# A change to a kernel

A Trainium2 kernel in raw Bass. Each change is traced through the code before it is run; then its result is given, and at the end why.

## The inputs

From the reference program:

~~~python
D_MODEL = 1024
BATCH = 1
SEQ = 256
DEPTH = 2
DEC_BATCH = 8
DEC_SEQ = 4
PAST_LEN = 1024
PAGE_SIZE = 128
C_CONV = 512
CONV_W = 31
N_HEADS = 8
N_KV = 2
HG = N_HEADS // N_KV
HEAD_DIM = 64
CMP_LEN = 32
CMP_STRIDE = 16
CMP_HID = 64
SLC_BLK = 64
N_SEL = 16
WINDOW = 512
ROPE_THETA = 10000.0
WIN_QBLK = 128
SLC_QBLK = 64
D_FF = ((-(-8 * D_MODEL // 3) + 255) // 256) * 256
ALPHA = (2.0 * DEPTH) ** 0.25
BETA = (8.0 * DEPTH) ** -0.25
LN_EPS = 1e-5
MASK_VALUE = -1e30
FORCE_SCORE = 1e4
KV_W = N_KV * HEAD_DIM
SPLIT_SIZES = (C_CONV, C_CONV, N_HEADS * HEAD_DIM, KV_W, KV_W, KV_W, KV_W, KV_W, KV_W, 3 * N_HEADS, D_MODEL, D_MODEL)
D_IN = sum(SPLIT_SIZES)
SCALE = HEAD_DIM ** -0.5
kernel_name = 'hybrid_conformer_nsa_decode_step'
~~~

The reference program's inputs, by name, type and shape:

~~~text
x_prompt: float32 [1, 256, 1024]
x_sample: float32 [8, 4, 1024]
cache_cmp_k: float32 [2, 80, 128, 2, 64]
cache_cmp_v: float32 [2, 80, 128, 2, 64]
cache_slc_k: float32 [2, 80, 128, 2, 64]
cache_slc_v: float32 [2, 80, 128, 2, 64]
state_win_k: float32 [2, 8, 512, 2, 64]
state_win_v: float32 [2, 8, 512, 2, 64]
state_conv: float32 [2, 8, 30, 512]
page_table: int32 [8, 8]
w_in: float32 [2, 1024, 4376]
cmp_pe_k: float32 [2, 32, 64]
cmp_w1_k: float32 [2, 32, 64, 64]
cmp_w2_k: float32 [2, 64, 64]
cmp_pe_v: float32 [2, 32, 64]
cmp_w1_v: float32 [2, 32, 64, 64]
cmp_w2_v: float32 [2, 64, 64]
conv_w: float32 [2, 31, 512]
conv_b: float32 [2, 512]
conv_ln_g: float32 [2, 512]
conv_ln_b: float32 [2, 512]
w_conv_out: float32 [2, 512, 1024]
w_attn_out: float32 [2, 512, 1024]
w_o: float32 [2, 1024, 1024]
ln1_g: float32 [2, 1024]
ln1_b: float32 [2, 1024]
w_gate: float32 [2, 1024, 2816]
w_up: float32 [2, 1024, 2816]
w_down: float32 [2, 2816, 1024]
ln2_g: float32 [2, 1024]
ln2_b: float32 [2, 1024]
~~~

## The kernel

This version passes the check below. Parts that the changes do not touch are left out, as marked.

~~~python
from contextlib import ExitStack
import numpy as np
import concourse.bass as bass
from concourse import mybir
F32 = mybir.dt.float32
F32R = mybir.dt.float32r
I32 = mybir.dt.int32
ALU = mybir.AluOpType
ACT = mybir.ActivationFunctionType
AX = mybir.AxisListType.X
P = 128
DEPTH, D_MODEL, SEQ, DEC_B, DEC_T = 2, 1024, 256, 8, 4
TOK = SEQ + DEC_B * DEC_T
NEW = DEC_B * DEC_T
PAST, PAGE, POOL = 1024, 128, 80
C_CONV, CONV_W = 512, 31
N_HEADS, N_KV, HD = 8, 2, 64
HG = N_HEADS // N_KV
CMP_LEN, STRIDE, SLC_BLK, WINDOW = 32, 16, 64, 512
D_FF = 2816
ALPHA = (2.0 * DEPTH) ** 0.25
EPS = 1e-5
# ... lines 23 to 25 left out
KD = D_MODEL // P
KC = C_CONV // P
KF = D_FF // P
# ... lines 29 to 33 left out
CH_IN = 8 + 6 + 4 + 16
CH_MIX = KD
CH_WO = KD
CH_GU = 2 * KF
CH_DOWN = KF
CHUNKS = CH_IN + CH_MIX + CH_WO + CH_GU + CH_DOWN
O_MIX = CH_IN
O_WO = O_MIX + 2 * KD
O_GU = O_WO + KD
O_DOWN = O_GU + 2 * KF
OUTS = O_DOWN + KD
SLOTS = 3
PAIRS = 3
AHEAD = SLOTS + PAIRS
EARLY = 18
FIRST_GU = CH_IN + CH_MIX + CH_WO
# ... lines 50 to 106 left out
def decoder_kernel(nc, xT, consts, page_table, weights, small, w1, w2, cmp_pages, slc_pages, win, past_u,
                   yT, kv_out, p_conv_out, s_conv_out, win_out):
    with ExitStack() as ctx:
        def tile(name, *free):
            return ctx.enter_context(nc.sbuf_tensor(name, [P] + list(free), F32))
        class Signal:
            def __init__(self, name, per_layer, unit=1, ahead=True):
                self.ahead = ahead
                self.sem, self.per_layer, self.unit, self.name = ctx.enter_context(nc.semaphore(name)), per_layer, unit, name
                self.count = 0
            def __call__(self, layer, k):
                assert (-self.per_layer if self.ahead else 0) < k <= self.per_layer, (self.name, k)
                return self.sem, layer * (self.per_layer * self.unit) + (self.per_layer * self.ahead + k) * self.unit
            def up(self, instruction):
                self.count += 1
                instruction.then_inc(self.sem, self.unit)
                return self.count
            def begin(self, eng):
                eng.sem_inc(self.sem, self.per_layer * self.unit)
            def end(self):
                assert self.count == self.per_layer, (self.name, self.count, self.per_layer)
        x_hi = ctx.enter_context(nc.sbuf_tensor("x_hi", [P, KD, TOK], F32R))
        x_lo = ctx.enter_context(nc.sbuf_tensor("x_lo", [P, KD, TOK], F32R))
        res = tile("res", KD * TOK)
        sq = tile("sq", KD * TOK)
# ... lines 132 to 135 left out
        conv = hid[:, 2 * KD * TOK:2 * KD * TOK + KC * TOK].rearrange("p (k t) -> p k t", k=KC)
        hid_hi = nc.alloc_sbuf_tensor_at("hid_hi", [P, KF, TOK], F32R, offset=hid_at)
        resv = res[:, :].rearrange("p (k t) -> p k t", k=KD)
        sqv = sq[:, :].rearrange("p (k t) -> p k t", k=KD)
# ... lines 140 to 146 left out
        nsa_hi = ctx.enter_context(nc.sbuf_tensor("nsa_hi", [P, KD, 24], F32R))
# ... lines 148 to 151 left out
        sig_u = tile("sig_u", 2, TOK)
# ... lines 153 to 166 left out
        xc = sq[:, 576:1088].rearrange("p (a s n) -> p a s n", a=2, s=8)
        h1 = res[:, 0:1040].rearrange("p (s c g b n) -> p s c g b n", s=2, c=2, g=2, b=2)
        hg = res[:, 1040:2064].rearrange("p (s c g b n) -> p s c g b n", s=2, c=2, g=2, b=2)
        hs = sq[:, 1152:1664].rearrange("p (c g b n) -> p c g b n", c=2, g=2, b=2)
        gel = sq[:, 1664:2176].rearrange("p (c g b n) -> p c g b n", c=2, g=2, b=2)
        h_bias = tile("h_bias", 2)
        gates_f = res[:, 0:TOK]
        gates = tile("gates", 3, 24)
# ... lines 175 to 185 stand in the diff
        w2_sb = tile("w2_sb", 2, 64)
        wch = tile("wch", SLOTS, 8, P)
        w_hi = ctx.enter_context(nc.sbuf_tensor("w_hi", [P, PAIRS, 8, P], F32R))
        w_lo = ctx.enter_context(nc.sbuf_tensor("w_lo", [P, PAIRS, 8, P], F32R))
        tap_s = res[:, KD * TOK - KC * NEW:].rearrange("p (c b t) -> p c b t", c=KC, b=DEC_B)
        hid_lo = nc.alloc_sbuf_tensor_at("hid_lo", [P, KF, TOK], F32R, offset=nc.sbuf_base + 4 * 2 * PAGES * 2 * P)
# ... lines 192 to 194 left out
        bank = [ctx.enter_context(nc.psum_tensor("proj%d" % i, [P, 512], F32)) for i in range(2)]
        ps_s = ctx.enter_context(nc.psum_tensor("ps_s", [P, 2, 512], F32))
        ps_w = ctx.enter_context(nc.psum_tensor("ps_w", [P, 512], F32))
        ps_t = ctx.enter_context(nc.psum_tensor("ps_t", [P, 2, 512], F32))
        ps_o = ctx.enter_context(nc.psum_tensor("ps_o", [P, 512], F32))
# ... lines 200 to 206 stand in the diff
            return sm[:, SMALL[name]]
        conv_w = s("conv_w").rearrange("p (c w) -> p c w", c=KC)
        nsa = s("nsa").rearrange("p (c w) -> p c w", c=KD)
        w1_sb = gate_b.rearrange("p k t -> p (k t)")[:, 0:2 * KD * P].rearrange("p (a c w) -> p a c w", a=2, c=KD)
# ... lines 211 to 213 left out
        chunk_in = [Signal("chunk_in%d" % i, slot_loads(i, CHUNKS, SLOTS), 16) for i in range(SLOTS)]
# ... lines 215 to 221 left out
        out_done = Signal("out_done", OUTS)
        down_used = Signal("down_used", CH_DOWN - sum((8 * m + 8) % KF == 0 for m in range(CH_DOWN)))
        gates_done = Signal("gates_done", 1)
        gates_turned = Signal("gates_turned", 1)
        turned = Signal("turned", 6)
        gout_turned = Signal("gout_turned", 2)
        v_turned = Signal("v_turned", 2)
# ... lines 229 to 235 stand in the diff
        gsum_done = Signal("gsum_done", 2)
        gt_done = Signal("gt_done", 2)
        gpv_done = Signal("gpv_done", 2)
        us_done = Signal("us_done", 8)
        ut_done = Signal("ut_done", 8)
        upv_done = Signal("upv_done", 8)
        out_read = [Signal("out_read%d" % i, OUTS // 2) for i in range(2)]
        ACT_ORDER, DVE_ORDER, POOL_ORDER = 256, 512, 64
        act_order = Signal("act_order", ACT_ORDER)
        gates_act = Signal("gates_act", 1)
        conv_hi_ready = Signal("conv_hi_ready", 1)
        attn_hi_ready = Signal("attn_hi_ready", 2)
        hid_hi_ready = Signal("hid_hi_ready", KF)
        gates_read = Signal("gates_read", 1)
        xc_ready = Signal("xc_ready", 1)
        hi_ready = Signal("hi_ready", CHUNKS)
        bias_half = Signal("bias_half", 1)
        x_hi_ready = Signal("x_hi_ready", 3 * KD)
        v_ready = Signal("v_ready", 2)
        h1_ready = Signal("h1_ready", 5)
# ... lines 256 to 262 stand in the diff
        gwin_ready = Signal("gwin_ready", 2)
        gexp2 = Signal("gexp2", 2)
        gpt_act = Signal("gpt_act", 2)
        uexp = Signal("uexp", 8)
        upt_ready = Signal("upt_ready", 8)
        ax_ready = Signal("ax_ready", 2)
        x_ready = Signal("x_ready", 2 * KD)
        ffn_tanh = Signal("ffn_tanh", KF)
        dve_order = Signal("dve_order", DVE_ORDER)
        conv_ready = Signal("conv_ready", 1)
        roped = Signal("roped", 6)
        qs_ready = Signal("qs_ready", 1)
# ... lines 275 to 282 stand in the diff
        x_sum = Signal("x_sum", 1)
        hid_lo_ready = Signal("hid_lo_ready", KF)
        conv_lo_ready = Signal("conv_lo_ready", 1)
        attn_lo_ready = Signal("attn_lo_ready", 2)
        pool_order = Signal("pool_order", POOL_ORDER)
        lo_ready = Signal("lo_ready", CHUNKS)
        conv_s_ready = Signal("conv_s_ready", 1)
        conv_act = Signal("conv_act", 1)
# ... lines 291 to 471 left out
                def do(i):
                    pool.wait_ge(*pool_order(layer, pool_order.up(i)))
# ... lines 474 to 488 left out
        def _(pe):
# ... lines 490 to 495 left out
            def start_out(layer, o):
                assert o == state["out"]
                state["out"] += 1
                pe.wait_ge(*out_read[o % 2](layer, o // 2))
                return bank[o % 2][:, 0:TOK]
            def project_x(layer, o, j, first):
                ps = start_out(layer, o)
                pe.wait_ge(*lo_ready(layer, j + 1))
                hi, lo = w_hi[:, j % PAIRS], w_lo[:, j % PAIRS]
                for kb in range(KD):
                    if first is not None:
                        pe.wait_ge(*x_lo_ready(layer, first + kb + 1))
                    mm(ps, hi[:, kb], x_hi[:, kb], start=kb == 0, stop=False)
                    mm(ps, lo[:, kb], x_hi[:, kb], start=False, stop=False)
                    last = mm(ps, hi[:, kb], x_lo[:, kb], start=False, stop=kb == KD - 1)
                out_done.up(last)
            def down(layer, n):
                ps = start_out(layer, O_DOWN + n)
                for kb in range(KF):
                    if n == 0:
                        pe.wait_ge(*hid_lo_ready(layer, kb + 1))
                    blk = n * KF + kb
                    j = CHUNKS - CH_DOWN + blk // 8
                    if blk % 8 == 0 or kb == 0:
                        pe.wait_ge(*lo_ready(layer, j + 1))
                    hi, lo = w_hi[:, j % PAIRS, blk % 8], w_lo[:, j % PAIRS, blk % 8]
                    mm(ps, hi, hid_hi[:, kb], start=kb == 0, stop=False)
                    mm(ps, lo, hid_hi[:, kb], start=False, stop=False)
                    last = mm(ps, hi, hid_lo[:, kb], start=False, stop=kb == KF - 1)
                    if blk % 8 == 7 and kb < KF - 1:
                        down_used.up(last)
                out_done.up(last)
            def branch_out(layer, n):
                src_hi, src_lo = (conv_hi, conv_lo) if n < KD else (attn_hi, attn_lo)
                ps = start_out(layer, O_MIX + n)
                j = CH_IN + n // 2
                pe.wait_ge(*lo_ready(layer, j + 1))
                for kb in range(4):
                    if n == KD and kb in (0, 3):
                        pe.wait_ge(*attn_lo_ready(layer, 1 + kb // 3))
                    hi, lo = w_hi[:, j % PAIRS, 4 * (n % 2) + kb], w_lo[:, j % PAIRS, 4 * (n % 2) + kb]
                    mm(ps, hi, src_hi[:, kb], start=kb == 0, stop=False)
                    mm(ps, lo, src_hi[:, kb], start=False, stop=False)
                    last = mm(ps, hi, src_lo[:, kb], start=False, stop=kb == 3)
                out_done.up(last)
            def fill(layer):
                o = state["out"]
                if o < CH_IN:
                    project_x(layer, o, o, None)
                else:
# ... lines 546 to 557 stand in the diff
                    pe.wait_ge(*hs_ready(layer, 4))
                    for c in range(2):
                        for sp_ in range(8):
                            last = mm(ps_w[:, 32 * c:32 * c + 32], w1_sb[:, c, sp_], xc[:, c, sp_], start=sp_ == 0, stop=sp_ == 7)
                else:
# ... lines 563 to 567 left out
                    else:
                        pe.wait_ge(*hs_ready(layer, i - 1))
                    ps = (ps_t[:, 0], ps_w)[i % 2]
                    for c in range(2):
                        for sp_ in range(8):
                            moving = pg[:, slot, :, c * P + sp_ * 16:c * P + sp_ * 16 + 16]
                            last = mm(ps[:, 256 * c:256 * c + 256], w1_sb[:, c, sp_], moving, start=sp_ == 0, stop=sp_ == 7)
                h_done.up(last)
            def second(layer, i):
                pe.wait_ge(*hg_ready(layer, i + 1))
                pe.wait_ge(*cmp_ready(layer, i))
                g = hg[0:64, i % 2]
                pe.wait_ge(*gates_read(layer, 1))
                pe.sem_inc(carrier_pe, 1)
                if i == 4:
# ... lines 583 to 586 left out
                    last = mm(ps_o[0:32, 64:128], hv[:, 0:32], w2_sb[0:64, 1], start=True, stop=True)
                else:
                    for gg in range(2):
                        mm(ps_o[64 * gg:64 * gg + 64, 0:P], w2_sb[0:64, 0], g[:, 0, gg], start=True, stop=True)
                    for b in range(2):
                        for gg in range(2):
                            last = mm(ps_o[0:64, P + (2 * b + gg) * 64:P + (2 * b + gg) * 64 + 64], g[:, 1, gg, b],
# ... lines 594 to 638 left out
            def group_scores(layer, gr):
# ... lines 640 to 660 left out
                for b in range(4):
                    last = mm(ps_w[32 * b:32 * b + 32, :], qs_rot[:, 4 * gr + b], wn[:, b, 0:WINDOW], start=True, stop=True)
# ... lines 663 to 675 left out
            def group_values(layer, gr):
# ... lines 677 to 680 left out
                for i in range(13):
                    for b in range(4):
                        slot, first = pages_of(gr, b)
# ... lines 684 to 689 left out
                        last = mm(ps_o[32 * b:32 * b + 32, 0:P], sq[:, i * P + 32 * b:i * P + 32 * b + 32], v, start=i == 0, stop=i == 12)
                gpv_done.up(last)
            def group_turn(layer, gr):
                pe.wait_ge(*gcopy_ready(layer, gr + 1))
# ... lines 694 to 701 stand in the diff
                    dst = ps_o[0:24, 0:TOK]
                    mm(dst, nsa_hi[:, kb], x_hi[:, kb], start=kb == 0, stop=False)
                    mm(dst, nsa_lo[:, kb], x_hi[:, kb], start=False, stop=False)
                    last = mm(dst, nsa_hi[:, kb], x_lo[:, kb], start=False, stop=kb == KD - 1)
                gates_done.up(last)
# ... lines 707 to 709 left out
                pe.wait_ge(*gates_act(layer, 1))
                for t, end in enumerate((P, 2 * P, TOK)):
                    last = pe.transpose(ps_s[:, 0, 24 * t:24 * t + 24], gates_f[0:24, end - P:end], k("ident")[0:24, 0:24])
# ... lines 713 to 715 left out
                for c in range(2):
                    for sp_ in range(8):
                        last = mm(ps_g[:, 2 * c:2 * c + 2], w1_sb[:, c, sp_], pe_emb[c][:, sp_], start=sp_ == 0, stop=sp_ == 7)
# ... lines 719 to 724 left out
                for i in range(6):
                    if i == 0:
                        pe.wait_ge(*out_read[0](layer, 9))
                        pe.wait_ge(*out_read[1](layer, 9))
                    if i == 2:
                        pe.wait_ge(*bias_ready(layer, 1))
                    if i >= 3:
                        pe.wait_ge(*roped(layer, i - 2))
                    src = k_raw[:, i] if i < 2 else q_raw[:, i - 2]
                    turned.up(mm(turn_ps[i][:, 0:TOK], k("turn"), src, start=True, stop=True))
                pe.wait_ge(*roped(layer, 4))
                for br, src in enumerate((VSL, VWI)):
                    for t in range(HALF):
                        last = pe.transpose(ps_s[:, 0, (2 * br + t) * P:(2 * br + t) * P + P], kv[:, src, t * P:t * P + P], k("ident"))
                v_turned.up(last)
                pe.wait_ge(*roped(layer, 5))
                pe.transpose(ps_s[0:32, 1, 0:P], kv[:, VWI, SEQ:TOK], k("ident"))
                v_turned.up(pe.transpose(ps_s[0:32, 1, P:2 * P], kv[:, VSL, SEQ:TOK], k("ident")))
                compress(layer, 3)
                second(layer, 2)
                fill(layer)
                second(layer, 3)
                compress(layer, 4)
# ... lines 748 to 757 stand in the diff
                spread_done.up(last)
                pe.wait_ge(*qs_ready(layer, 1))
                steps = {"g": (group_scores, group_transpose, group_values), "u": (unit_scores, unit_transpose, unit_values)}
                group_scores(layer, 0)
                for at, (kind, n) in enumerate(JOBS):
# ... lines 763 to 774 left out
                        steps[next_kind][0](layer, m)
                    for _f in range(fills[2]):
                        fill(layer)
# ... lines 778 to 804 stand in the diff
            act.wait_ge(x_in, 16)
            now = {}
            for c in range(KD):
                nc.scalar.activation(x_hi[:, c], resv[:, c], ACT.Copy).then_inc(first_hi, 1)
            def high_part(layer, n):
                user, back = before(n, CHUNKS, PAIRS)
                act.wait_ge(*chunk_in[n % SLOTS](layer, n // SLOTS + 1))
                signal, count = last_use(user)
                act.wait_ge(*signal(layer, count - back * signal.per_layer))
                hi_ready.up(nc.scalar.activation(w_hi[:, n % PAIRS].rearrange("p k n -> p (k n)"),
                                                 wch[:, n % SLOTS].rearrange("p k n -> p (k n)"), ACT.Copy))
            def do(out, in_, func, sig=None, wait=True, **kw):
                i = nc.scalar.activation(out, in_, func, **kw)
                sig = sig or act_order
                n = sig.up(i)
                if wait:
                    act.wait_ge(*sig(now["layer"], n))
            def read_out(o, out, func, wait=False, **kw):
                act.wait_ge(*out_done(now["layer"], o + 1))
                i = nc.scalar.activation(out, bank[o % 2][:, 0:TOK], func, **kw)
                i.then_inc(out_read[o % 2].sem, 1)
            def h1_copy(layer, i):
                act.wait_ge(*h_done(layer, i + 1))
                act.wait_ge(*hs_ready(layer, i - 1))
# ... lines 829 to 831 left out
                ps = (ps_t[:, 0], ps_w)[i % 2]
                for g in range(2):
# ... lines 834 to 836 left out
                    for c in range(2):
                        do(dst[:, c], src[:, c], ACT.Copy, h1_ready if g and c else None, wait=g and c)
            def gelu_act(layer, i):
# ... lines 840 to 842 left out
                act.wait_ge(*hs_ready(layer, i + 1))
                do(gf, hsf, ACT.Square, hsq_ready)
                act.wait_ge(*hin_ready(layer, i + 1))
                do(gf, gf, ACT.Tanh, hth_ready, scale=GELU_C)
            def second_out(layer, i):
                act.wait_ge(*w2_done(layer, i + 1))
                if i == 4:
                    act.wait_ge(*us_done(layer, 0))
                    act.wait_ge(*upv_done(layer, 0))
                    for g in range(2):
                        do(kp_cmp[64 * g:64 * g + 64, 16 * g:16 * g + 16], ps_o[64 * g:64 * g + 64, 0:16], ACT.Copy, scale=0.5, wait=False)
                    do(vp_cmp[0:32].rearrange("p (g d) -> p g d", g=2)[:, 0], ps_o[0:32, 64:128], ACT.Copy,
                       scale=k("own_kv")[0:32, 0:1])
                    do(vp_cmp[0:32].rearrange("p (g d) -> p g d", g=2)[:, 1], ps_o[0:32, 64:128], ACT.Copy,
                       scale=k("own_kv")[0:32, 1:2])
                    do(vp_cmp[0:32], vp_cmp[0:32], ACT.Copy, cmp_ready, scale=0.5)
                    return
                b = 2 * i
                do(k_cmp[:, b:b + 2], ps_o[:, 0:P].rearrange("p (b n) -> p b n", b=2), ACT.Copy, scale=0.5, wait=False)
# ... lines 862 to 875 stand in the diff
                base = (u % 2) * 1056
                pr = res[:, base:base + 1024].rearrange("p (a n) -> p a n", a=4)
                pc = res[:, base + 1024:base + 1056].rearrange("p (a n) -> p a n", a=2)
                if part == 0:
                    act.wait_ge(*uneg(layer, u + 1))
                    for a in range(6):
                        v = pr[:, a, 0:n] if a < 4 else pc[:, a - 4]
                        do(v, v, ACT.Exp, uexp if a == 5 else None, wait=False, bias=top[:, a:a + 1], accum_out=total[:, a:a + 1])
# ... lines 884 to 893 left out
            def group_act(layer, gr, part):
# ... lines 895 to 900 left out
                elif part == 1:
                    act.wait_ge(*gneg2(layer, gr + 1))
                    v = res[:, C_NS:C_END]
                    do(v, v, ACT.Exp, wait=False, bias=top[:, 1:2], accum_out=total[:, 1:2])
# ... lines 905 to 915 left out
            with layers(act) as layer:
# ... lines 917 to 949 left out
                act.wait_ge(*bias_ready(layer, 1))
# ... lines 951 to 953 left out
                act.wait_ge(*out_read[0](layer, 5))
                act.wait_ge(*out_read[1](layer, 5))
                for c in range(2):
                    for g in range(2):
                        for par in range(2):
                            src = kv[64 * g:64 * g + 64, KCR + c, 0:SEQ].rearrange("p (n s q) -> p q s n", q=2, s=8)[:, par]
                            last = c and g and par
                            do(xc[64 * par:64 * par + 64, c, :, 16 * g:16 * g + 16], src, ACT.Copy, xc_ready if last else None, wait=False)
# ... lines 962 to 964 left out
                do(v_tok[:].rearrange("p a b n -> p (a b n)"), ps_s[:, 0], ACT.Copy, v_ready, wait=False)
# ... lines 966 to 970 left out
                act.wait_ge(*roped(layer, 2))
# ... lines 972 to 976 left out
                fill_out()
                second_out(layer, 3)
                h1_copy(layer, 4)
# ... lines 980 to 990 stand in the diff
                    do(conv[:, c], conv[:, c], ACT.Identity, scale=half_gb[:, c:c + 1], bias=half_gb[:, KC + c:KC + c + 1], wait=c == KC - 1)
                do(sq[:, 0:KC * TOK], conv.rearrange("p k t -> p (k t)"), ACT.Tanh, swish_ready)
                def window_out(gr):
# ... lines 994 to 999 left out
                act.wait_ge(*conv_act(layer, 1))
                do(conv_hi[:].rearrange("p k t -> p (k t)"), sq[:, 0:KC * TOK], ACT.Copy, conv_hi_ready)
                for at, (kind, n) in enumerate(JOBS):
# ... lines 1003 to 1022 left out
                    if (kind, n) in (("u", 5), ("u", 7)):
                        blocks = slice(0, 3) if n == 5 else slice(3, 4)
                        act.wait_ge(*uo_ready(layer, n + 1))
                        do(attn_hi[:, blocks], attn[:, blocks], ACT.Copy, attn_hi_ready, wait=False)
                for which in range(2):
                    if which == 0:
                        act.wait_ge(*x_sum(layer, 1))
                        do(res[:], res[:], ACT.Copy, ax_ready, scale=ALPHA)
                        for c in range(KD):
                            act.wait_ge(*mixed_ready(layer, c + 1))
# ... lines 1033 to 1040 stand in the diff
                            if i >= 2:
                                act.wait_ge(*out_read[0](layer, O_GU // 2 + i - 1))
                            do(act_t[:, i % 2], bank[0][:, 0:TOK], ACT.Tanh, ffn_tanh, wait=False, scale=0.5)
                            high_part(layer, FIRST_GU + 2 * i + PAIRS)
                            high_part(layer, FIRST_GU + 2 * i + PAIRS + 1)
                            act.wait_ge(*out_read[1](layer, O_GU // 2 + i + 1))
                            do(hid_hi[:, i], act_g[:, i % 2], ACT.Copy, hid_hi_ready, wait=False)
# ... lines 1048 to 1070 stand in the diff
            for sig in owned:
                sig.end()
# ... lines 1073 to 1079 stand in the diff
            for c in range(KD):
                dve.wait_ge(first_hi, c + 1)
                v.tensor_tensor(x_lo[:, c], resv[:, c], x_hi[:, c].bitcast(F32), ALU.subtract).then_inc(first_lo, 1)
            dve.wait_ge(zeroed, 1)
            now = {}
            def do(i, sig=None, wait=True):
                sig = sig or dve_order
                n = sig.up(i)
                if wait:
                    dve.wait_ge(*sig(now["layer"], n))
            def read_out(o, i, wait=True):
                i.then_inc(out_read[o % 2].sem, 1)
                if wait:
                    dve.wait_ge(*out_read[o % 2](now["layer"], o // 2 + 1))
            def convolve(n):
                for _ in range(n):
                    c, tap = next(now["taps"])
                    out, in_ = conv[:, c, 0:SEQ], u_p[:, c, tap:tap + SEQ]
                    if tap:
                        dve.wait_ge(*dve_order(now["layer"], now["tap_at"][c]))
# ... lines 1100 to 1107 left out
            def compress_dve(layer, i, fill=0):
# ... lines 1109 to 1121 left out
                else:
                    ps = (ps_t[:, 0], ps_w)[i % 2]
# ... lines 1124 to 1135 left out
                dve.wait_ge(*hsq_ready(layer, i + 1))
                do(v.tensor_scalar(gf, gf, 0.044715, 1.0, ALU.mult, ALU.add))
                do(v.tensor_tensor(gf, gf, hsf, ALU.mult), hin_ready)
                convolve(fill - fill // 2)
                dve.wait_ge(*hth_ready(layer, i + 1))
                dve.wait_ge(*w2_done(layer, i - 1))
                if i == 4:
                    for c in range(2):
                        at = 256 * c
                        do(v.scalar_tensor_tensor(out=hgf[:, at:at + 32], in0=gf[:, 32 * c:32 * c + 32], scalar=1.0,
# ... lines 1146 to 1164 stand in the diff
                base = (u % 2) * 1056
                pr = res[:, base:base + 1024].rearrange("p (a n) -> p a n", a=4)
                pc = res[:, base + 1024:base + 1056].rearrange("p (a n) -> p a n", a=2)
                dve.wait_ge(*us_done(layer, u + 1))
# ... lines 1169 to 1174 left out
                do(v.scalar_tensor_tensor(out=pr[:, :, 0:n], in0=src, scalar=SCALE, in1=mask, op0=ALU.mult, op1=ALU.add), wait=False)
# ... lines 1176 to 1260 left out
            with layers(dve) as layer:
# ... lines 1262 to 1288 left out
                dve.wait_ge(*gates_read(layer, 1))
# ... lines 1290 to 1293 left out
                dve.wait_ge(*bias_half(layer, 1))
# ... lines 1295 to 1299 left out
                for i in range(6):
# ... lines 1301 to 1305 left out
                    do(v.tensor_tensor(dst, dst, rope_t, ALU.add), roped)
# ... lines 1307 to 1309 left out
                for gg in range(2):
                    rows = slice(64 * gg, 64 * gg + 64)
                    for src, dst in ((q_raw, qs_raw), (q_rot, qs_rot)):
                        for hh in range(HG):
# ... lines 1314 to 1321 stand in the diff
                for gr in range(2):
                    do(v.tensor_reduce(gates_s[:, gr], gate_t[:, gr].rearrange("p h n -> p n h"), AX, ALU.add))
                outs = iter(range(18, O_MIX + KD))
                def merge(n):
                    gate = (gate_a[:, n] if n < KD else gate_b[:, n - KD])
                    o = O_MIX + n
                    dve.wait_ge(*out_done(layer, o + 1))
# ... lines 1329 to 1334 left out
                def low_attention(i, blocks):
                    dve.wait_ge(*attn_hi_ready(layer, i + 1))
# ... lines 1337 to 1370 left out
                def low_features(c, n, source):
                    dve.wait_ge(*x_hi_ready(layer, n + 1))
                    do(v.tensor_tensor(x_lo[:, c], source[:, c], x_hi[:, c].bitcast(F32), ALU.subtract), x_lo_ready, wait=False)
                for n in range(KD):
                    merge(KD + n)
                    do(v.tensor_tensor(gate_a[:, n], gate_a[:, n], gate_b[:, n], ALU.add), mixed_ready, wait=False)
# ... lines 1377 to 1379 left out
                def low_hidden(i):
                    dve.wait_ge(*hid_hi_ready(layer, i + 1))
                    do(v.tensor_tensor(hid_lo[:, i], act_g[:, i % 2], hid_hi[:, i].bitcast(F32), ALU.subtract), hid_lo_ready)
                for which in range(2):
                    if which == 1:
                        for i in range(KF):
                            o = O_GU + 2 * i
                            dve.wait_ge(*ffn_tanh(layer, i + 1))
                            read_out(o, v.scalar_tensor_tensor(out=act_g[:, i % 2], in0=act_t[:, i % 2], scalar=1.0, in1=bank[0][:, 0:TOK],
                                                               op0=ALU.add, op1=ALU.mult))
                            dve.wait_ge(*out_done(layer, o + 2))
                            read_out(o + 1, v.tensor_tensor(act_g[:, i % 2], act_g[:, i % 2], bank[1][:, 0:TOK], ALU.mult))
# ... lines 1392 to 1408 stand in the diff
            for sig in owned:
                sig.end()
def _arrange(a):
# ... lines 1412 to 1417 left out
    for l in range(DEPTH):
# ... lines 1419 to 1433 left out
        def cols(v):
# ... lines 1435 to 1483 left out
~~~

## The check

Each version is built for the chip and then run in the instruction-level simulator with its race detector on. The run must end, and the outputs must be finite and agree with the reference within bounds. A version can fail by a data race, a semaphore race, a deadlock, NaN or inf, wrong values, a read of memory that it has not written, or a refusal by the build. The simulator fills memory that was never written with NaN and refuses most reads of bytes that still belong to an earlier tile.

## Change 1, to the kernel above

~~~diff
--- before.py
+++ after.py
@@ -175,11 +175,13 @@
         gates_s = tile("gates_s", 2, 3)
         half_gb = tile("half_gb", 2 * KC)
         rstd = sig_u[:, 1]
+        sums = sig_u[:, 0]
         act_t, act_g = q_raw[:, 0:2], q_raw[:, 2:4]
         top = tile("top", 8)
         imp = tile("imp", 2, 16)
         drop = tile("drop", 16)
         eps = tile("eps", 1)
+        warm = tile("warm", 1)
         cst = tile("cst", N_CONST)
         vp_cmp = cst[:, CONST["spread"]][:, 0:P]
         sm = tile("sm", N_SMALL)
@@ -200,7 +202,8 @@
         ps_m = ps_t[:, 0, :]
         ps_g = ps_t[:, 1, :]
         turn_ps = [ps_s[:, 0, :], ps_s[:, 1, :], ps_g] * 2
-        stat_ps = [a[:, 0:TOK] for a in (ps_g, ps_m, ps_s[:, 0], ps_s[:, 1], ps_s[:, 0], ps_s[:, 1])]
+        conv_mean, conv_var = ps_g[:, 0:TOK], ps_m[:, 0:TOK]
+        seed_ps, mean_ps, square_ps = ps_g[:, 0:TOK], ps_s[:, 0, 0:TOK], ps_s[:, 1, 0:TOK]
         def k(name):
             return cst[:, CONST[name]]
         def s(name):
@@ -229,7 +232,7 @@
         bias_done = Signal("bias_done", 1)
         h_done = Signal("h_done", 5)
         w2_done = Signal("w2_done", 5)
-        stat_done = Signal("stat_done", 6)
+        stat_done = Signal("stat_done", 8)
         spread_done = Signal("spread_done", 1)
         gm_done = Signal("gm_done", 2)
         gs_done = Signal("gs_done", 2)
@@ -256,7 +259,8 @@
         hsq_ready = Signal("hsq_ready", 5)
         hth_ready = Signal("hth_ready", 5)
         cmp_ready = Signal("cmp_ready", 5)
-        squared = Signal("squared", 10)
+        squared = Signal("squared", 2 + 2 * KD)
+        mean_squared = Signal("mean_squared", 2)
         sd_ready = Signal("sd_ready", 3)
         swish_ready = Signal("swish_ready", 1)
         gexp1 = Signal("gexp1", 2)
@@ -275,8 +279,11 @@
         hs_ready = Signal("hs_ready", 5)
         hin_ready = Signal("hin_ready", 5)
         hg_ready = Signal("hg_ready", 5)
-        centered = Signal("centered", 10)
-        normed = Signal("normed", 10)
+        centered = Signal("centered", 2)
+        normed = Signal("normed", 2 + 2 * 5)
+        seed_ready = Signal("seed_ready", 2)
+        var_ready = Signal("var_ready", 2)
+        partial_ready = Signal("partial_ready", 4)
         nsa_ready = Signal("nsa_ready", 1)
         bias_ready = Signal("bias_ready", 1)
         x_lo_ready = Signal("x_lo_ready", 3 * KD)
@@ -546,12 +553,40 @@
                     if o == O_MIX:
                         pe.wait_ge(*conv_lo_ready(layer, 1))
                     branch_out(layer, o - O_MIX)
-            def statistics(layer, n, source, mean, ready):
-                ps = stat_ps[stat_done.count]
-                for kb in range(n):
+            def conv_statistics(layer, source, ps, ready):
+                for kb in range(KC):
                     ready(kb)
-                    last = mm(ps, mean, source[:, kb], start=kb == 0, stop=kb == n - 1)
+                    last = mm(ps, k("mean_c"), source[:, kb], start=kb == 0, stop=kb == KC - 1)
                 stat_done.up(last)
+            def features_summed(layer, which, kb):
+                o = (O_WO, O_DOWN)[which] + kb
+                return out_read[o % 2](layer, o // 2 + 1)
+            def seed_mean(layer, which):
+                pe.wait_ge(*features_summed(layer, which, 0))
+                stat_done.up(mm(seed_ps, k("mean_d"), resv[:, 0], start=True, stop=True))
+            def features_statistics(layer, which):
+                pe.wait_ge(*partial_ready(layer, 2 * which + 1))
+                mm(mean_ps, k("mean_d"), sums, start=True, stop=False)
+                pe.wait_ge(*partial_ready(layer, 2 * which + 2))
+                mm(square_ps, k("mean_d"), sqv[:, 0], start=True, stop=False)
+                pe.wait_ge(*features_summed(layer, which, KD - 1))
+                stat_done.up(mm(mean_ps, k("mean_d"), resv[:, KD - 1], start=False, stop=True))
+                pe.wait_ge(*squared(layer, 2 + KD * which + KD))
+                stat_done.up(mm(square_ps, k("mean_d"), sqv[:, KD - 1], start=False, stop=True))
+            def project_two(layer, o, j, first):
+                ps = [start_out(layer, o), start_out(layer, o + 1)]
+                for i in range(2):
+                    pe.wait_ge(*lo_ready(layer, j + i + 1))
+                for kb in range(KD):
+                    pe.wait_ge(*x_lo_ready(layer, first + kb + 1))
+                    last = []
+                    for i in range(2):
+                        hi, lo = w_hi[:, (j + i) % PAIRS], w_lo[:, (j + i) % PAIRS]
+                        mm(ps[i], hi[:, kb], x_hi[:, kb], start=kb == 0, stop=False)
+                        mm(ps[i], lo[:, kb], x_hi[:, kb], start=False, stop=False)
+                        last.append(mm(ps[i], hi[:, kb], x_lo[:, kb], start=False, stop=kb == KD - 1))
+                for i in range(2):
+                    out_done.up(last[i])
             def compress(layer, i):
                 if i == 4:
                     pe.wait_ge(*xc_ready(layer, 1))
@@ -694,8 +729,9 @@
                 gout_turned.up(pe.transpose(ps_o[:, P:2 * P], group_rows, k("ident")))
             with layers(pe) as layer:
                 state["out"] = 0
-                for o in range(8):
-                    project_x(layer, o, o, -KD if o == 0 else None)
+                project_two(layer, 0, 0, -KD)
+                for o in range(2, 8):
+                    project_x(layer, o, o, None)
                 pe.wait_ge(*nsa_ready(layer, 1))
                 pe.wait_ge(*uo_ready(layer, 0))
                 for kb in range(KD):
@@ -748,10 +784,10 @@
                 pe.wait_ge(*conv_ready(layer, 1))
                 pe.wait_ge(*conv_s_ready(layer, 1))
                 pe.wait_ge(*roped(layer, 6))
-                statistics(layer, KC, conv, k("mean_c"), lambda kb: None)
+                conv_statistics(layer, conv, conv_mean, lambda kb: None)
                 second(layer, 4)
                 fill(layer)
-                statistics(layer, KC, sqv, k("mean_c"), lambda kb: pe.wait_ge(*squared(layer, kb // 2 + 1)))
+                conv_statistics(layer, sqv, conv_var, lambda kb: pe.wait_ge(*squared(layer, kb // 2 + 1)))
                 pe.wait_ge(*centered(layer, 2))
                 for gr in range(2):
                     last = mm(ps_g[:, 24 * gr:24 * gr + 24], k("spread")[P - NEW:, gr * P:gr * P + P], gates[P - NEW:, 2], start=True, stop=True)
@@ -778,27 +814,25 @@
                     steps[kind][2](layer, n)
                 for n in range(KD):
                     branch_out(layer, KD + n)
-                for which in range(2):
-                    if which == 0:
-                        for n in range(KD):
-                            project_x(layer, O_WO + n, CH_IN + CH_MIX + n, 0 if n == 0 else None)
-                        first = O_WO
-                    else:
-                        for n in range(2 * KF):
-                            project_x(layer, O_GU + n, CH_IN + CH_MIX + CH_WO + n, KD if n == 0 else None)
-                        for n in range(KD):
-                            down(layer, n)
-                        first = O_DOWN
-                    def summed(kb):
-                        pe.wait_ge(*out_read[(first + kb) % 2](layer, (first + kb) // 2 + 1))
-                    statistics(layer, KD, resv, k("mean_d"), summed)
-                    statistics(layer, KD, sqv, k("mean_d"), lambda kb: pe.wait_ge(*squared(layer, 3 + 4 * which + kb // 2)))
+                project_two(layer, O_WO, CH_IN + CH_MIX, 0)
+                seed_mean(layer, 0)
+                for n in range(2, KD):
+                    project_x(layer, O_WO + n, CH_IN + CH_MIX + n, None)
+                features_statistics(layer, 0)
+                project_two(layer, O_GU, FIRST_GU, KD)
+                for n in range(2, 2 * KF):
+                    project_x(layer, O_GU + n, FIRST_GU + n, None)
+                for n in range(KD):
+                    down(layer, n)
+                    if n == 1:
+                        seed_mean(layer, 1)
+                features_statistics(layer, 1)
             for sig in (out_done, down_used, gates_turned, gout_turned, gates_done, turned, v_turned, bias_done, h_done, w2_done, stat_done, spread_done, gm_done, gs_done,
                         gsum_done, gt_done, gpv_done, us_done, ut_done, upv_done):
                 sig.end()
         @block.scalar
         def _(act):
-            owned = (act_order, conv_hi_ready, attn_hi_ready, hid_hi_ready, gates_act, hi_ready, bias_half, x_hi_ready, gates_read, xc_ready, v_ready, h1_ready, hsq_ready, hth_ready, cmp_ready, squared, sd_ready,
+            owned = (act_order, conv_hi_ready, attn_hi_ready, hid_hi_ready, gates_act, hi_ready, bias_half, x_hi_ready, gates_read, xc_ready, v_ready, h1_ready, hsq_ready, hth_ready, cmp_ready, squared, mean_squared, sd_ready,
                      swish_ready, gexp1, gwin_ready, gexp2, gpt_act, uexp, upt_ready, ax_ready, x_ready, ffn_tanh)
             for sig in owned + (out_read[0], out_read[1], kv_stored, conv_stored, win_stored):
                 sig.begin(act)
@@ -862,14 +896,27 @@
                 v = ps_o[0:64, P:3 * P].rearrange("p (b n) -> p b n", b=2)
                 do(v_misc[32:64, b:b + 2], v[0:32], ACT.Copy, scale=0.5, wait=False)
                 do(v_misc[64:95, b:b + 2], v[32:63], ACT.Copy, cmp_ready, scale=0.5)
-            def norm_sd_squares(layer, which, source, n):
-                for part in range(n // 2):
+            def conv_squares(layer):
+                for part in range(2):
                     cols = slice(2 * part * TOK, 2 * (part + 1) * TOK)
-                    act.wait_ge(*centered(layer, (4 * which - 2 if which else 0) + part + 1))
-                    do(sq[:, cols], source[:, cols], ACT.Square, squared, wait=False)
-            def norm_sd_root(layer, which):
-                act.wait_ge(*stat_done(layer, 2 * which + 2))
-                do(rstd, stat_ps[2 * which + 1], ACT.Sqrt, sd_ready, bias=eps[:, 0:1])
+                    act.wait_ge(*centered(layer, part + 1))
+                    do(sq[:, cols], conv.rearrange("p k t -> p (k t)")[:, cols], ACT.Square, squared, wait=False)
+            def features_square(layer, which, n):
+                if n:
+                    o = (O_WO, O_DOWN)[which] + n
+                    act.wait_ge(*out_read[o % 2](layer, o // 2 + 1))
+                else:
+                    act.wait_ge(*seed_ready(layer, which + 1))
+                do(sqv[:, n], resv[:, n], ACT.Square, squared, wait=False)
+            def features_root(layer, which):
+                act.wait_ge(*stat_done(layer, 3 * which + 4))
+                do(sqv[:, 1], mean_ps, ACT.Square, mean_squared, wait=False)
+                do(warm[:], eps[:, 0:1], ACT.Sqrt, wait=False)
+                act.wait_ge(*var_ready(layer, which + 1))
+                do(rstd, rstd, ACT.Sqrt, sd_ready)
+            def conv_root(layer):
+                act.wait_ge(*stat_done(layer, 2))
+                do(rstd, conv_var, ACT.Sqrt, sd_ready, bias=eps[:, 0:1])
             def unit_act(layer, u, part):
                 t = u % HALF
                 n = P * (t + 1)
@@ -980,11 +1027,11 @@
                 gelu_act(layer, 4)
                 act.dma_start(p_conv_out[bass.ds(layer, 1)].rearrange("a p c t -> p (a c) t"), u_p[:, :, SEQ:SEQ + TAIL]).then_inc(conv_stored.sem, 16)
                 act.dma_start(s_conv_out[bass.ds(layer, 1)].rearrange("a p c b t -> p (a c) b t"), u_s[:]).then_inc(conv_stored.sem, 16)
-                norm_sd_squares(layer, 0, conv.rearrange("p k t -> p (k t)"), KC)
+                conv_squares(layer)
                 act.wait_ge(const_in, 16)
                 second_out(layer, 4)
                 fill_out()
-                norm_sd_root(layer, 0)
+                conv_root(layer)
                 group_act(layer, 0, 0)
                 act.wait_ge(*normed(layer, 2))
                 for c in range(KC):
@@ -1033,8 +1080,10 @@
                             do(x_hi[:, c], gate_a[:, c], ACT.Copy, x_hi_ready, wait=False)
                             if c % 2:
                                 high_part(layer, CH_IN + (KD + c) // 2 + PAIRS)
-                        for n in range(CH_IN + CH_MIX + PAIRS, CH_IN + CH_MIX + CH_WO + PAIRS):
-                            high_part(layer, n)
+                        for n in range(KD - 1):
+                            high_part(layer, CH_IN + CH_MIX + PAIRS + n)
+                            features_square(layer, 0, n)
+                        features_square(layer, 0, KD - 1)
                     else:
                         for i in range(KF):
                             act.wait_ge(*out_done(layer, O_GU + 2 * i + 1))
@@ -1048,23 +1097,29 @@
                             if i == 2:
                                 act.wait_ge(*x_lo_ready(layer, 2 * KD))
                                 do(res[:], res[:], ACT.Copy, ax_ready, scale=ALPHA)
-                        for n in range(CHUNKS - CH_DOWN + PAIRS, CHUNKS):
-                            high_part(layer, n)
-                        high_part(layer + 1, 0)
-                    norm_sd_squares(layer, 1 + which, res[:], KD)
-                    if which == 1:
-                        high_part(layer + 1, 1)
-                    norm_sd_root(layer, 1 + which)
+                        n = 0
+                        for c in range(CH_DOWN - 1):
+                            if n < KD - 1 and 8 * c + 7 >= KF * (n + 1) + 4:
+                                features_square(layer, 1, n)
+                                n += 1
+                            j = CHUNKS - CH_DOWN + PAIRS + c
+                            high_part(*((layer, j) if j < CHUNKS else (layer + 1, j - CHUNKS)))
+                        assert n == KD - 1
+                        features_square(layer, 1, KD - 1)
+                    features_root(layer, which)
+                    if which == 0:
+                        high_part(layer, FIRST_GU + PAIRS - 1)
                     gn, bn = (s("g1"), s("b1")) if which == 0 else (s("g2"), s("b2"))
                     for c in range(KD):
-                        if c % 2 == 0:
-                            act.wait_ge(*normed(layer, 3 + 4 * which + c // 2))
+                        if c < 2 or c % 2 == 0:
+                            act.wait_ge(*normed(layer, 2 + 5 * which + (c + 1 if c < 2 else 2 + c // 2)))
                         do(resv[:, c], resv[:, c], ACT.Identity, x_ready, scale=gn[:, c:c + 1], bias=bn[:, c:c + 1], wait=False)
                         if c:
                             act.wait_ge(*x_ready(layer, KD * which + c))
                             do(x_hi[:, c - 1], resv[:, c - 1], ACT.Copy, x_hi_ready, wait=False)
                     act.wait_ge(*x_ready(layer, KD * which + KD))
                     do(x_hi[:, KD - 1], resv[:, KD - 1], ACT.Copy, x_hi_ready, wait=True)
+                    do(warm[:], eps[:, 0:1], ACT.Tanh, wait=False)
                 high_part(layer + 1, 2)
                 act.sem_inc(act_order.sem, ACT_ORDER - act_order.count)
                 act_order.count = ACT_ORDER
@@ -1073,7 +1128,7 @@
         @block.vector
         def _(dve):
             v = nc.vector
-            owned = (dve_order, conv_lo_ready, attn_lo_ready, hid_lo_ready, nsa_ready, bias_ready, x_lo_ready, x_sum, conv_ready, roped, qs_ready, hs_ready, hin_ready, hg_ready, centered, normed, conv_act,
+            owned = (dve_order, conv_lo_ready, attn_lo_ready, hid_lo_ready, nsa_ready, bias_ready, x_lo_ready, x_sum, conv_ready, roped, qs_ready, hs_ready, hin_ready, hg_ready, var_ready, seed_ready, partial_ready, centered, normed, conv_act,
                      spread_read, gneg1, gimp, gneg2, gp_ready, gpt_dve, gcopy_ready, go_ready, us_read, uneg, up_ready, uo_ready, mixed_ready)
             for sig in owned:
                 sig.begin(dve)
@@ -1146,19 +1201,71 @@
                                                   in1=hsf[:, 32 * c:32 * c + 32], op0=ALU.add, op1=ALU.mult), hg_ready if c else None)
                 else:
                     do(v.scalar_tensor_tensor(out=hgf, in0=gf, scalar=1.0, in1=hsf, op0=ALU.add, op1=ALU.mult), hg_ready)
-            def center(layer, which, source, n):
-                dve.wait_ge(*stat_done(layer, 2 * which + 1))
-                ps = stat_ps[2 * which]
-                for part in range(n // 2):
-                    two = source[:, 2 * part:2 * part + 2]
-                    do(v.tensor_tensor(two, two, ps.unsqueeze(1).broadcast_to([P, 2, TOK]), ALU.subtract), centered, wait=False)
-                dve.wait_ge(*centered(layer, centered.count))
-            def normalise(layer, which, source, n):
-                dve.wait_ge(*sd_ready(layer, which + 1))
+            def conv_center(layer):
+                dve.wait_ge(*stat_done(layer, 1))
+                for part in range(2):
+                    two = conv[:, 2 * part:2 * part + 2]
+                    do(v.tensor_tensor(two, two, conv_mean.unsqueeze(1).broadcast_to([P, 2, TOK]), ALU.subtract), centered, wait=False)
+                dve.wait_ge(*centered(layer, 2))
+            def conv_normalise(layer):
+                dve.wait_ge(*sd_ready(layer, 1))
                 do(v.reciprocal(rstd, rstd))
-                for part in range(n // 2):
-                    two = source[:, 2 * part:2 * part + 2]
+                for part in range(2):
+                    two = conv[:, 2 * part:2 * part + 2]
                     do(v.tensor_tensor(two, two, rstd.unsqueeze(1).broadcast_to([P, 2, TOK]), ALU.mult), normed, wait=False)
+            def features_norm(layer, which, low):
+                first = (O_WO, O_DOWN)[which]
+                def add_out(n, wait=True):
+                    o = first + n
+                    dve.wait_ge(*out_done(layer, o + 1))
+                    read_out(o, v.scalar_tensor_tensor(out=resv[:, n], in0=bank[o % 2][:, 0:TOK], scalar=0.5, in1=resv[:, n],
+                                                       op0=ALU.mult, op1=ALU.add), wait=wait)
+                def shift(n):
+                    do(v.scalar_tensor_tensor(out=resv[:, n], in0=seed_ps, scalar=-float(KD), in1=resv[:, n], op0=ALU.mult, op1=ALU.add),
+                       None if n else seed_ready)
+                def add_square(n):
+                    dve.wait_ge(*squared(layer, 2 + KD * which + n + 1))
+                    do(v.tensor_tensor(sqv[:, 0], sqv[:, 0], sqv[:, n], ALU.add), partial_ready if n == KD - 2 else None)
+                dve.wait_ge(*ax_ready(layer, which + 1))
+                add_out(0)
+                dve.wait_ge(*stat_done(layer, 3 * which + 3))
+                shift(0)
+                shift(1)
+                for n in range(1, KD - 1):
+                    add_out(n)
+                    do(v.tensor_tensor(sums, resv[:, 0] if n == 1 else sums, resv[:, n], ALU.add), partial_ready if n == KD - 2 else None)
+                    shift(n + 1)
+                    if n > 1:
+                        add_square(n - 1)
+                add_square(KD - 2)
+                add_out(KD - 1, wait=False)
+                def subtract(c):
+                    two = resv[:, c:c + 2]
+                    do(v.tensor_tensor(two, two, mean_ps.unsqueeze(1).broadcast_to([P, 2, TOK]), ALU.subtract))
+                def scale(c, n):
+                    some = resv[:, c:c + n]
+                    do(v.tensor_tensor(some, some, rstd.unsqueeze(1).broadcast_to([P, n, TOK]), ALU.mult), normed, wait=False)
+                dve.wait_ge(*mean_squared(layer, which + 1))
+                dve.wait_ge(*stat_done(layer, 3 * which + 5))
+                do(v.scalar_tensor_tensor(out=rstd, in0=square_ps, scalar=EPS, in1=sqv[:, 1], op0=ALU.add, op1=ALU.subtract), var_ready)
+                subtract(0)
+                dve.wait_ge(*sd_ready(layer, which + 2))
+                do(v.reciprocal(rstd, rstd))
+                scale(0, 1)
+                scale(1, 1)
+                subtract(2)
+                low(0)
+                scale(2, 2)
+                low(1)
+                subtract(4)
+                low(2)
+                scale(4, 2)
+                low(3)
+                subtract(6)
+                low(4)
+                scale(6, 2)
+                for c in range(5, KD):
+                    low(c)
             def unit_first(layer, u):
                 t = u % HALF
                 n = P * (t + 1)
@@ -1314,8 +1421,8 @@
                             i = v.tensor_copy(dst[rows, :, gg, hh], src[rows, hh, SEQ:TOK].rearrange("p (b t) -> p b t", b=DEC_B))
                             do(i, qs_ready if gg and dst is qs_rot and hh == HG - 1 else None, wait=False)
                 compress_dve(layer, 4)
-                center(layer, 0, conv, KC)
-                normalise(layer, 0, conv, KC)
+                conv_center(layer)
+                conv_normalise(layer)
                 dve.wait_ge(*spread_done(layer, 1))
                 do(v.tensor_tensor(gate_t[:], ps_g[:, 0:48].rearrange("p (a h n) -> p a h n", a=2, n=3),
                                    k("head").unsqueeze(1).unsqueeze(3).broadcast_to([P, 2, 8, 3]), ALU.mult), spread_read)
@@ -1392,17 +1499,7 @@
                             if i:
                                 low_hidden(i - 1)
                         low_hidden(KF - 1)
-                    first = O_WO if which == 0 else O_DOWN
-                    dve.wait_ge(*ax_ready(layer, which + 1))
-                    for n in range(KD):
-                        o = first + n
-                        dve.wait_ge(*out_done(layer, o + 1))
-                        read_out(o, v.scalar_tensor_tensor(out=resv[:, n], in0=bank[o % 2][:, 0:TOK], scalar=0.5, in1=resv[:, n],
-                                                           op0=ALU.mult, op1=ALU.add), wait=False)
-                    center(layer, 1 + which, resv, KD)
-                    normalise(layer, 1 + which, resv, KD)
-                    for c in range(KD):
-                        low_features(c, KD * (which + 1) + c, resv)
+                    features_norm(layer, which, lambda c: low_features(c, KD * (which + 1) + c, resv))
                     dve.wait_ge(*x_lo_ready(layer, KD * (which + 2)))
                 dve.sem_inc(dve_order.sem, DVE_ORDER - dve_order.count)
                 dve_order.count = DVE_ORDER
~~~

### Trace

1. Hunks in order.
   - Tiles: `sums = sig_u[:, 0]` and a 4-byte `warm`.
   - PSUM names: `conv_mean`/`conv_var` on `ps_g`/`ps_m`; `seed_ps` on `ps_g`, `mean_ps` on `ps_s[:,0]`, `square_ps` on `ps_s[:,1]`.
   - Signals: `stat_done` 8, `squared` 18, `mean_squared` 2, `centered` 2, `normed` 12, `seed_ready` 2, `var_ready` 2, `partial_ready` 4.
   - PE: `seed_mean`, `features_statistics`, `project_two`; its layer body is reordered.
   - ACT: single-block squares, `features_root`, warm activations, `high_part` calls moved.
   - DVE: `features_norm` replaces the sum, center, normalise and low parts.

2. Signal totals. `stat_done`: conv 2, then seed, mean, square per norm: 3,4,5 and 6,7,8. Waits `3*which+3`, `+4`, `+5` name exactly these. `squared`: 2 + 8 + 8 = 18; PE's `2 + KD*which + KD` is 10 and 18. `normed`: 2, then `scale` at (0,1),(1,1),(2,2),(4,2),(6,2), so 12. `partial_ready`: the sums at n=6 and `add_square(6)`, in that order, twice. New names appear in an `owned` tuple, so begin and end run for them. Counts agree.

3. Arithmetic. Does the new variance equal the old? If `mean_d` is the 1/1024 matrix its name says, the seed times `-float(KD)` removes the mean of the first 128 features. `shift(0)`, `shift(1)` and `shift(n + 1)` for n=1..6 cover all eight blocks once. A per-token constant does not change a layer norm. `sums` holds blocks 0..6 and `resv[:, KD - 1]` is added on PE; `sqv[:,0]` gathers squares 1..6 and block 7 follows. `(square + EPS) - mean²` is right, and the shift limits cancellation. The operation has one PSUM input, as VectorE requires.

4. Block 0 order. Could `shift(0)` overwrite `resv[:,0]` under PE's seed read? DVE waits `stat_done` 3 (or 6) first, and PE waits `features_summed(...,0)`, raised by `add_out(0)`. ACT's square 0 waits `seed_ready`. For n≥1, `shift(n)` is waited before `add_out(n)`, and square n waits that `out_read`.

5. PSUM. Mean and square accumulate interleaved, but `ps_s` is [P,2,512] fp32, so each half is its own 2 KiB bank and one start flag cannot clear the other's bits, as the Trainium skill's PSUM page describes. Could ACT and DVE read `mean_ps` together? DVE waits `mean_squared` before its subtracts. ACT reads `mean_ps` after `stat_done` 4 while PE writes only the other bank. In `project_two` the two outputs are in `bank[0]` and `bank[1]`, each claimed by `start_out`; `out_done` goes up from each bank's own last matmul, in issue order.

6. `sqv[:,1]` reuse. ACT overwrites it with mean². Had `add_square(1)` finished? `stat_done` 4 follows PE's wait on `partial_ready` 2, raised by the last waited `add_square(6)`. Closed. `rstd` passes from DVE (`var_ready`) to ACT (`sd_ready`) to DVE's reciprocal. `subtract(6)` writes block 7 only after `stat_done` 5, which follows square 7 and both PE reads.

7. Normalise pipeline. Could `low(1)` wait on ACT while ACT waits on DVE? x_hi 1 is issued at c=2, after `normed` third of the norm, which is `scale(2, 2)`, ahead of `low(1)`. `low(2)` needs c=3, with no new wait. `low(3)` needs c=4 and `scale(4, 2)` precedes. `low(4)` needs c=5, no wait. `low(5)` needs c=6, after `scale(6, 2)`. No cycle.

8. First norm, chunks. ACT does chunk 45+n, then square n. PE has chunks 42, 43, 44 from the mix loop (c=3, 5, 7), so `project_two` can start. Output n needs `out_read` of n-2; `add_out(n-2)` sits behind `add_square(n-4)`, whose square was issued earlier. Chunks 45..51 plus `FIRST_GU + PAIRS - 1` = 52 give the old set; the next one is 53. `project_two` at `O_GU` needs only 50 and 51.

9. Second norm, the tight place. With c = 0..20, squares 0..6 are issued at c = 3, 6, 8, 11, 14, 17, 19; the assertion n==7 holds. Square 0 needs `seed_ready`, hence PE's `seed_mean(layer, 1)` after `down(1)`, ending at block 43. At c=3, high parts c=0..2 have supplied local chunks 3, 4, 5, reaching block 47. PE can get there. Middle: square 3 at c=11 needs block 87, and chunks to 13 are issued. Last: square 6 at c=19 needs block 153, chunk 19. At c=19 and 20 the calls are next layer's 0 and 1; with CHUNKS=116, chunk 1 shares pair 1 with chunk 115, so it waits for the end of `down(7)`. That needs `add_out(5)`, which needs square 3 for `add_square(3)`: already issued. Chunk 2 follows at the end, as before.

10. New overlap during `down`. ACT now writes `sq`, and DVE `sums`, while PE still reads `hid_hi` and `hid_lo`. `sq` and `sig_u` are separately allocated tiles; the aliased tensors sit at `hid_at` and at `nc.sbuf_base + ...`, whose values lie partly in left-out lines. No printed line shows an overlap.

11. Warm activations. `warm` is written by ACT only and never read; `eps` is already used as a bias. Consecutive writes have a waited ACT instruction between them (from the Sqrt to the Tanh `sd_ready`, then the `x_hi` copy with `wait=True`; from the Tanh to the next Sqrt the `ax_ready` copy). After the last Tanh the balancing `sem_inc` on `act_order` adds an exact remainder, so a later exact-total wait still requires the Tanh's increment. Order budgets gain 4 on ACT and about 42 on DVE out of 256 and 512; the prior totals are partly left out.

12. Layer start. `project_two(layer, 0, 0, -KD)` waits `x_lo_ready` from -7 to 0, inside the 24-wide ahead range. Outputs 0 and 1 wait on the previous layer's last reads, `add_out(6)` and `add_out(7)`. `O_DOWN + 7` = 109 gives `out_read` 55, the maximum of OUTS // 2.

13. Forecast: no fault found. The riskiest place is ACT's in-stream squares against weight chunks, closed by `8 * c + 7 >= KF * (n + 1) + 4`, with block 43 inside chunk 5 for the seed. Remaining doubt lies in unseen aliases and in the order budgets. The version is expected to pass.

Verdict before the run: it passes the check (chance of passing: 80 in 100).

### Result

The version passed the check. It also gave the right result on a Trainium2 chip.

## Why change 1 passed

A near version failed with a data race:

~~~text
PsumBankConflict: PSUM bank conflict (core 0): Activation READ(ps_s) and the earlier DVE READ(ps_s) both use PSUM bank 2, partitions 0-31, and nothing orders them: the earlier instruction is DVE instruction #452 and engine Activation is only synchronized with DVE instructions through #451.
Prior Instruction I-12452 : DVE TensorTensor wait:S[stat_done]>=R[DVE_tmp_11877] out=[dt.float32@res_set:[[2304, 128], [1, 576]]] in=[dt.float32@res_set:[[2304, 128], [1, 576]], dt.float32@ps_s_set:[[1024, 128], [0, 2], [1, 288]]] op=AluOpType.subtract  update:S[dve_order]++1
[cut]
~~~

From that version to this one:

~~~diff
--- before.py
+++ after.py
@@ -909,5 +909,5 @@
                     act.wait_ge(*seed_ready(layer, which + 1))
                 do(sqv[:, n], resv[:, n], ACT.Square, squared, wait=False)
-            def features_mean_square(layer, which):
+            def features_root(layer, which):
                 act.wait_ge(*stat_done(layer, 3 * which + 4))
                 do(sqv[:, 1], mean_ps, ACT.Square, mean_squared, wait=False)
@@ -1107,5 +1107,5 @@
                         assert n == KD - 1
                         features_square(layer, 1, KD - 1)
-                    features_mean_square(layer, which)
+                    features_root(layer, which)
                     if which == 0:
                         high_part(layer, FIRST_GU + PAIRS - 1)
@@ -1246,14 +1246,13 @@
                     some = resv[:, c:c + n]
                     do(v.tensor_tensor(some, some, rstd.unsqueeze(1).broadcast_to([P, n, TOK]), ALU.mult), normed, wait=False)
-                dve.wait_ge(*stat_done(layer, 3 * which + 4))
-                subtract(0)
                 dve.wait_ge(*mean_squared(layer, which + 1))
                 dve.wait_ge(*stat_done(layer, 3 * which + 5))
                 do(v.scalar_tensor_tensor(out=rstd, in0=square_ps, scalar=EPS, in1=sqv[:, 1], op0=ALU.add, op1=ALU.subtract), var_ready)
-                subtract(2)
+                subtract(0)
                 dve.wait_ge(*sd_ready(layer, which + 2))
                 do(v.reciprocal(rstd, rstd))
                 scale(0, 1)
                 scale(1, 1)
+                subtract(2)
                 low(0)
                 scale(2, 2)
~~~

The change gives `mean_ps`, one PSUM bank, two readers. ACT runs `do(sqv[:, 1], mean_ps, ACT.Square, mean_squared, wait=False)` after `stat_done` 4 or 7, and DVE's `subtract` broadcasts the same `mean_ps`. The rule is on the Trainium skill's PSUM page: two engines must not access one bank and quadrant at once, reads against reads included. The message applies it too.

In this version `dve.wait_ge(*mean_squared(layer, which + 1))` stands before every `subtract`. DVE therefore reads the bank only after ACT's Square has completed.

The near version ran `subtract(0)` straight after `dve.wait_ge(*stat_done(layer, 3 * which + 4))`, the same event that frees ACT's Square, and waited for `mean_squared` only afterwards. Its message fits: I-12452 is a DVE subtract waiting on `stat_done`, with a `[0, 2], [1, 288]` broadcast from `ps_s`, against an ACT read of `ps_s` in bank 2. The ACT instruction is not named; that Square is the only printed ACT read of `ps_s` that `stat_done` 4 or 7 frees. Its `subtract(2)` already followed the wait, and only `subtract(0)` stood straight after a `stat_done` wait, so the DVE instruction of the message is `subtract(0)`.

`square_ps` is the other half of `ps_s`, a separate 2 KiB bank, so the variance read does not meet the mean read.

The trace in hindsight. The forecast was right. Step 5 decided it: it asked whether ACT and DVE could read `mean_ps` together and closed that with "DVE waits `mean_squared` before its subtracts", the line whose position differs in the near version. 

The closing step ranked the interleaved weight chunks as riskiest; the near run shows the shared bank was the place that broke. Step 10 rested on left-out lines for the aliases, and step 11 on left-out totals for the order budgets. The passing run settles DVE's order budget, since `__call__` asserts every waited count, and showed no overlap; the right result on the chip is separate evidence that no alias corrupted the output there.

To carry over. When a change makes ScalarE and VectorE both read one PSUM result, check that one engine's read waits for the other's completion; a shared wait on the matmul does not separate two reads of the same bank and quadrant.
